# A change to a kernel

A Trainium2 kernel in Tile. Each change is traced through the code before it is run; then its result is given, and at the end why.

## The inputs

From the reference program:

~~~python
D_MODEL = 1024
BATCH = 1
SEQ = 4096
DEPTH = 1
HEAD_DIM = 64
GROUP_W = D_MODEL // 4
HEADS_PER_MIXER = GROUP_W // HEAD_DIM
MIX_W = 4 * GROUP_W
NORM_EPS = 1e-6
GDN_CONV = 4
GDN_CHUNK = 64
SGU_CHUNK = 128
SGU_LN_EPS = 1e-5
SC_CONV = 3
RW_DECAY_LORA = 64
RW_AAA_LORA = 64
RW_GATE_LORA = 128
RW_GN_EPS = 64e-5
RW_IN_W = 3 * GROUP_W + RW_DECAY_LORA + RW_AAA_LORA + RW_GATE_LORA
IN_SIZES = (3 * GROUP_W, GROUP_W, HEADS_PER_MIXER, HEADS_PER_MIXER, GROUP_W, GROUP_W,
            GROUP_W, GROUP_W, GROUP_W, RW_IN_W)
IN_W = sum(IN_SIZES)
N_GROUPS = 8
EXPERTS_PER_GROUP = 8
N_EXPERTS = N_GROUPS * EXPERTS_PER_GROUP
TOP_K = 2
D_EXPERT = 256
MOE_BLOCK = 128
kernel_name = "hybrid_headgroup_gdn_sgu_conv_rwkv7_hmoe"
F32 = jnp.float32
~~~

The reference program's inputs, by name, type and shape:

~~~text
x: float32 [1, 4096, 1024]
c: float32 [1, 1024]
ada_w: float32 [1, 1024, 6144]
ada_b: float32 [1, 6144]
mix_norm_g: float32 [1, 1024]
ffn_norm_g: float32 [1, 1024]
w_in: float32 [1, 1024, 3336]
w_out: float32 [1, 1024, 1024]
gdn_conv_w: float32 [1, 4, 768]
gdn_a_log: float32 [1, 4]
gdn_dt_bias: float32 [1, 4]
gdn_norm_g: float32 [1, 64]
sgu_ln_g: float32 [1, 256]
sgu_ln_b: float32 [1, 256]
sgu_w: float32 [1, 4, 128, 128]
sgu_b: float32 [1, 4, 128]
sc_conv_w: float32 [1, 3, 256]
rw_mu: float32 [1, 1024]
rw_w0: float32 [1, 256]
rw_w_up: float32 [1, 64, 256]
rw_a0: float32 [1, 256]
rw_a_up: float32 [1, 64, 256]
rw_g_up: float32 [1, 128, 256]
rw_k_k: float32 [1, 256]
rw_k_a: float32 [1, 256]
rw_r_k: float32 [1, 4, 64]
rw_gn_g: float32 [1, 256]
rw_gn_b: float32 [1, 256]
moe_w_group: float32 [1, 1024, 8]
moe_b_group: float32 [1, 8]
moe_w_router: float32 [1, 1024, 64]
moe_b_router: float32 [1, 64]
moe_w_gate: float32 [1, 64, 1024, 256]
moe_w_up: float32 [1, 64, 1024, 256]
moe_w_down: float32 [1, 64, 256, 1024]
final_norm_g: float32 [1024]
~~~

## The kernel

This version passes the check below. Parts that the changes do not touch are left out, as marked.

~~~python
import heapq
import math
from contextlib import ExitStack, nullcontext
import concourse.bass as bass
import concourse.tile as tile
from concourse import mybir
F32 = mybir.dt.float32
F32R = mybir.dt.float32r
BF = mybir.dt.bfloat16
I32 = mybir.dt.int32
U32 = mybir.dt.uint32
AF = mybir.ActivationFunctionType
# ... lines 13 to 16 left out
D = 1024
KT = 8
TB = 512
TM = 256
CH = 64
CB = TM // CH
DN = 2 * 2 * CB * 65 * CH
XN = 2 * 2 * CB * 2 * 32 * 32
HALF = [slice(0, 64), slice(64, 128)]
# ... lines 26 to 29 left out
def tp(tc, name, bufs=1, **k):
# ... lines 31 to 33 left out
class Trunk:
# ... lines 35 to 74 left out
    def act(self, out, in_, func, bias=0.0, scale=1.0, accum_out=None):
# ... lines 76 to 79 left out
        if func not in CHEAP and self.act_load is not None:
            ins = getattr(i, "ins", i)
            self.tc.add_manual_dep(ins, self.act_load.name, NOSYNC, reason="table order")
            self.act_cur.append(ins)
        return i
    def consts(self):
        nc, A = self.nc, self.A
        cp = self.cp = self.ctx.enter_context(tp(self.tc, "cp", 1))
        self.dram = self.ctx.enter_context(self.tc.tile_pool(name="dram", bufs=1, space=DRAM))
        def aff(name, shape, fill, keep, tests):
            t = cp.tile(shape, F32, name=name)
            nc.gpsimd.memset(t, keep)
            for pattern, base, cm, op in tests:
                nc.gpsimd.affine_select(t, t, pattern=pattern, compare_op=op, fill=fill, base=base,
                                        channel_multiplier=cm)
            return t
        self.ident = aff("ident", [128, 128], 0.0, 1.0, [([[1, 128]], 0, -1, ALU.is_equal)])
        self.tri2 = cp.tile([128, 128], F32, name="tri2")
        nc.vector.memset(self.tri2, 0.0)
        for s in HALF:
            nc.vector.memset(self.tri2[s, s], 1.0)
        self.sum2 = cp.tile([128, 128], F32R, name="sum2")
        nc.vector.tensor_copy(self.sum2, self.tri2)
        nc.gpsimd.affine_select(self.tri2, self.tri2, pattern=[[1, 128]], compare_op=ALU.is_ge, fill=0.0,
                                base=0, channel_multiplier=-1)
        self.eps = {}
    def parts(self, pool, x, bufs):
        hi, lo = (pool.tile([128, 512], F32R, name="sum" + n, tag="sumh", bufs=bufs) for n in "hl")
        x = x.rearrange("p h t -> p (h t)")
        self.act(hi, x, AF.Copy)
        self.nc.vector.tensor_tensor(lo, x, hi.bitcast(F32), op=ALU.subtract)
        return hi, lo
    def sums(self, ps, x):
        for i in range(2):
            self.nc.tensor.matmul(ps.rearrange("p h t -> p (h t)"), self.sum2, x[i], start=not i, stop=bool(i))
    def const_col(self, v):
        if v not in self.eps:
            t = self.cp.tile([128, 1], F32, name=f"cc{len(self.eps)}")
            self.nc.vector.memset(t, v)
            self.eps[v] = t
        return self.eps[v]
    def col(self, pool, src, n, name):
        t = pool.tile([128, n], F32, name=name)
        self.nc.sync.dma_start(t, src.rearrange("(n p) -> p n", p=128))
        return t
    def row(self, pool, src, n, name):
        t = pool.tile([128, n], F32, name=name)
        self.nc.sync.dma_start(t, bass.AP(tensor=src.tensor, offset=src.offset, ap=[[0, 128], [1, n]]))
        return t
    def rsqrt_small(self, pool, x, eps, scale, tag):
        nc = self.nc
        shape = list(x.shape)
        v = pool.tile(shape, F32, name=tag + "v", tag=tag + "v")
        nc.vector.tensor_scalar(v, x, scale, eps, op0=ALU.mult, op1=ALU.add)
        r = pool.tile(shape, F32, name=tag + "r", tag=tag + "r")
        self.use_set(LNEXP)
        self.act(r, v, AF.Ln)
        self.act(r, r, AF.Exp, scale=-0.5)
        t = pool.tile(shape, F32, name=tag + "t", tag=tag + "t")
        nc.vector.tensor_tensor(t, r, r, op=ALU.mult)
        nc.vector.tensor_tensor(t, t, v, op=ALU.mult)
        nc.vector.tensor_scalar(t, t, -0.5, 1.5, op0=ALU.mult, op1=ALU.add)
        nc.vector.tensor_tensor(r, r, t, op=ALU.mult)
        return r
    def ada_begin(self, pool, psum, ptag):
        nc, A = self.nc, self.A
        self.cact = self.cp.tile([128, KT], F32, name="cact")
        nc.sync.dma_start(self.cact, A["c"].rearrange("o (k p) -> p (o k)", p=128))
        self.use_set(SILU)
        self.act(self.cact, self.cact, AF.Silu)
        self.one_c = self.cp.tile([128, 1], F32, name="one_c")
        nc.vector.memset(self.one_c, 1.0)
        v = pool.tile([128, 128], F32, name="adav", tag="jk")
        nc.sync.dma_start(v[0:2 * KT], A["ada_b"][0, 0:2 * D].rearrange("(n p) -> n p", p=128))
        nc.sync.dma_start(v[2 * KT:3 * KT], A["mix_norm_g"][0].rearrange("(n p) -> n p", p=128))
        ps = psum.tile([128, 512], F32, name="adap", tag=ptag)
        nc.tensor.transpose(ps[:, :3 * KT], v[0:3 * KT], self.ident[0:3 * KT, 0:3 * KT])
        self.adab = pool.tile([128, 3 * KT], F32, name="adab")
        nc.vector.tensor_copy(self.adab, ps[:, :3 * KT])
        self.modd = self.dram.tile([6, D], F32, name="modd")
    def ada_step(self, pool, j, k, hp=None):
        nc, A = self.nc, self.A
        V = nc.vector
        if k == 0:
            self.ada_acc = pool.tile([128, D], F32, name="adaa", tag="adaa", bufs=2)
        m = 512 if hp else D
        for c in range(0, D, m):
            w = hp.tile([128, m], F32R, name="adaw", tag="hsl").bitcast(F32) if hp else pool.tile([128, m], F32, name="adaw", tag="hx", bufs=6)
            nc.sync.dma_start(w, A["ada_w"][0, k * 128:k * 128 + 128, j * D + c:j * D + c + m])
            acc = self.ada_acc[:, c:c + m]
            if k == 0:
# ... lines 171 to 184 stand in the diff
                              row[0:1].rearrange("o (q k) -> o q k", k=KT))
        else:
            nc.sync.dma_start(self.modd[j:j + 1], row[0:1])
    def mod_row(self, pool, j):
        t = pool.tile([128, D], F32, name=f"modr{j}")
        self.nc.sync.dma_start(t, self.modd[j][None, :].to_broadcast([128, D]))
        return t
    def h_setup(self, pool, hp, psum, ptag):
        nc = self.nc
        mod = self.cp.tile([128, 2, KT], F32, name="mod")
        for j in range(2):
            for k in range(KT):
                self.ada_step(pool, j, k, hp)
            ps = psum.tile([128, 512], F32, name="adap", tag=ptag)
            for q in range(KT):
                nc.tensor.matmul(ps[:, q:q + 1], self.ada_acc[:, q * 128:q * 128 + 128], self.one_c, start=True, stop=True)
            nc.vector.tensor_tensor(mod[:, j, :], ps[:, 0:KT], self.adab[:, j * KT:j * KT + KT], op=ALU.add)
        self.hsh, self.hsc = mod[:, 0, :], mod[:, 1, :]
        nc.vector.scalar_tensor_tensor(self.hsc, self.hsc, 1.0, self.adab[:, 2 * KT:], op0=ALU.add, op1=ALU.mult)
        self.hs_hi = self.dram.tile([self.NT, KT, 128, TB], F32, name="hs_hi")
        self.hs_lo = self.dram.tile([self.NT, KT, 128, TB], F32, name="hs_lo")
    def h_rows(self, pool, t):
        nc, A = self.nc, self.A
        x = A["x"][0]
        ss = pool.tile([128, 4], F32, name="hss", tag="hss", bufs=2)
        xs = []
        for q in range(4):
            xt = pool.tile([128, D], F32, name="hx", tag="hx", bufs=6)
            r0 = t * TB + q * 128
            nc.sync.dma_start(xt, x[r0:r0 + 128, :])
            jk = pool.tile([128, D], BF, name="hjk", tag="jk")
            self.act(jk, xt, AF.Square, accum_out=ss[:, q:q + 1])
            xs.append(xt)
        return xs, ss
    def h_norm(self, pool, xs, ss):
        r = self.rsqrt_small(pool, ss, 1e-6, 1.0 / D, "hr")
        for q in range(4):
            self.nc.vector.tensor_scalar(xs[q], xs[q], r[:, q:q + 1], None, op0=ALU.mult)
    def h_make(self, pool, hp, psum, ptag, t, xs, h):
        nc = self.nc
        for k in range(KT):
            ps = psum.tile([128, 512], F32, name="hps", tag=ptag)
            for q in range(4):
                nc.tensor.transpose(ps[:, q * 128:(q + 1) * 128], xs[q][:, k * 128:(k + 1) * 128], self.ident)
            f = pool.tile([128, TB], F32, name="hf", tag="hf", bufs=2)
            self.act(f, ps, AF.Identity, bias=self.hsh[:, k:k + 1], scale=self.hsc[:, k:k + 1])
            hi = hp.tile([128, TB], F32R, name="hhi", tag="hsl")
            nc.vector.tensor_copy(hi, f)
            lo = hp.tile([128, TB], F32R, name="hlo", tag="hsl")
            nc.vector.tensor_tensor(lo, f, hi.bitcast(F32), op=ALU.subtract)
            nc.gpsimd.dma_start(self.hs_hi[t, k], hi.bitcast(F32))
            self.h_ins = nc.gpsimd.dma_start(self.hs_lo[t, k], lo.bitcast(F32)).ins
            h[0].append(hi)
            h[1].append(lo)
            yield
    def h_load(self, hp, t, go=lambda f: f()):
        n = TB // TM
        s = slice((t % n) * TM, (t % n) * TM + TM)
        xs = [hp.tile([128, KT, TM], F32R, name=nm, tag=nm) for nm in ("hhi", "hlo")]
        for k in range(0, KT, 2):
            for x, src in zip(xs, (self.hs_hi, self.hs_lo)):
                go(lambda x=x, src=src, k=k: self.nc.sync.dma_start(
                    x[:, k:k + 2, :].bitcast(F32), src[t // n, k:k + 2, :, s].rearrange("k p t -> p k t")))
        return [[x[:, k, :] for k in range(KT)] for x in xs]
    def h_next(self, hp, t, gen):
        loads = []
        if t + 1 < len(self.seq) and t + 1 != self.S // TM:
            self.hl.append(self.h_load(hp, self.seq[t + 1], loads.append))
        for i, x in enumerate(gen):
            if i >= 9 and i % 2 and loads:
                loads.pop(0)()
            yield x
        for f in loads:
            f()
    def fill_load(self, i, names, wp, hp, raw):
        yield from self.conv_load(names, wp, raw)
        if self.seq[self.S // TM:]:
            self.hl.append(self.h_load(hp, self.conv_at[i]))
        yield
    def h_raw(self, hp):
# ... lines 265 to 270 left out
    def w_tiles(self, pool, n, name):
        w = []
        for g in range((n + 255) // 256):
            m = min(n - 256 * g, 256)
            w.append([pool.tile([128, KT, m], F32R, name=f"{name}{g}{x}") for x in ("h", "l")])
# ... lines 276 to 314 left out
    def inv_setup(self, pool):
# ... lines 316 to 319 left out
        for i in range(2):
# ... lines 321 to 323 left out
            self.xds.append(xd)
# ... lines 325 to 331 left out
        for i in range(2):
            self.xb.append(pool.tile([128, 2 * CB, CH], F32, name=f"xb{i}"))
# ... lines 334 to 346 left out
        with self.tc.high_priority(offset=PRI):
# ... lines 348 to 416 left out
    def rwkv_setup(self, wp, hp, pool):
# ... lines 418 to 426 left out
        self.w0 = self.row(pool, A["rw_w0"][0], 256, "w0")
# ... lines 428 to 446 left out
        for n in ("rw_gn_g", "rw_gn_b"):
# ... lines 448 to 450 left out
            self.gn.append(x)
# ... lines 452 to 460 left out
        for i in range(2):
            dp = pool.tile([128, 2, CB, CH + 1], F32, name=f"rdp{i}")
            nc.vector.memset(dp[:, :, :, 0:1], 1.0)
            self.rdp.append(dp)
# ... lines 465 to 473 left out
        self.act(dst, ps, AF.Copy, scale=self.omu[:, c:c + 1])
# ... lines 475 to 511 left out
        ps = P()
# ... lines 513 to 523 left out
        ps = P()
# ... lines 525 to 552 left out
        ps = P()
        self.sums(ps, parts)
        rs = T("rrs")
        self.act(rs, ps, AF.Ln, bias=self.const_col(1e-12))
# ... lines 557 to 563 left out
        ps = P()
# ... lines 565 to 571 left out
        self.act(di, ps, AF.Exp, scale=-1.0)
# ... lines 573 to 587 left out
        ps = P()
# ... lines 589 to 595 left out
    def rwkv_gram(self, pool, psum, t):
# ... lines 597 to 602 left out
        for c in range(CB):
            pgs = [psum.tile([128, 2, 2, CH], F32, name="pg", tag="pg") for _ in HALF]
            for hp in range(2):
                for pg, rows in zip(pgs, HALF):
                    nc.tensor.matmul(pg[:, hp].rearrange("p a t -> p (a t)"),
                                     st["L"][rows, hp, c].rearrange("p a t -> p (a t)"),
                                     st["R"][rows, hp, c].rearrange("p a t -> p (a t)"), start=True, stop=True)
            for par in range(2):
                nc.vector.tensor_tensor(g4[c][:, :, par], pgs[par],
                                        self.gmask[:, None].to_broadcast([128, 2, 2, CH]), op=ALU.mult)
                rows = HALF[par]
                nc.vector.tensor_copy(N[rows, c], g4[c][rows, :, par, 0, :])
# ... lines 615 to 617 left out
        for c in range(CB):
            dc = st["dc"][:, :, c - 1] if c else self.sts[t - 1]["dc"][:, :, CB - 1] if t else None
            for par in range(2):
                rows = HALF[par]
                a = g4[c][rows, :, par, 0, :]
                if dc is None:
                    nc.gpsimd.tensor_copy(a, R[rows, :, c, 0, :])
                else:
                    nc.gpsimd.tensor_tensor(a, R[rows, :, c, 0, :], dc[rows, :, None].to_broadcast([64, 2, CH]), op=ALU.mult)
# ... lines 627 to 670 left out
            py = psum.tile([128, 2, 64], F32, name="py", tag="py")
# ... lines 672 to 740 left out
        ps = psum.tile([128, CB, 2, CH], F32, name="pbig", tag="inv")
# ... lines 742 to 748 left out
        ps = psum.tile([128, 2, TM], F32, name="pbig", tag="inv")
# ... lines 750 to 779 left out
    def first_setup(self, wp, pool, rawp, psum, ptag):
        nc, A = self.nc, self.A
        self.mix_setup(pool, 6, 2)
        self.lng = self.row(pool, A["sgu_ln_g"][0], 256, "lng")
        self.lnb = self.row(pool, A["sgu_ln_b"][0], 256, "lnb")
# ... lines 785 to 794 left out
        ps = psum.tile([128, 4, 128], F32, name="wsp", tag=ptag)
# ... lines 796 to 803 left out
        self.alog = self.row(self.cp, A["gdn_a_log"][0], 4, "alog")
        self.dtb = self.row(self.cp, A["gdn_dt_bias"][0], 4, "dtb")
        self.gab = self.cp.tile([128, self.S // 128, 8], F32, name="gab")
    def first_tile(self, pool, psum, t, h, norm, make):
# ... lines 808 to 817 left out
        for s in range(4):
# ... lines 819 to 831 left out
            vf.append(g)
        us = []
        for hp in range(2):
# ... lines 835 to 838 left out
            us.append(u)
        r = self.rsqrt_small(pool, mv[:, :, 1], 1e-5, 1.0, "fr")
        norm()
# ... lines 842 to 846 left out
        for c in range(2):
            ps = P()
            for _ in self.project_g(ps, self.f_x, h, c * 128):
                if c and not has_conv:
                    next(make, 0), next(make, 0)
            d = T(f"fx{c}", 1)
            self.rwkv_shift(d, ps, c)
            xx.append(d)
# ... lines 855 to 868 left out
        if has_conv:
            lora()
            P1 = lambda: P()[:, None, :]
            for hp in range(2):
                n = 0
                for _ in self.short_conv(T, P1, self.f_c, h, slice(hp, hp + 1), tk):
                    n += 1
                    if hp and n > 8:
                        next(make, 0), next(make, 0)
        for _ in make:
# ... lines 879 to 893 left out
    def short_conv(self, T, P, w, h, hs, tk):
# ... lines 895 to 897 left out
        shape = (128, nh, n)
        def project(g):
            ps = P()
            for i in range(nh):
                yield from self.project_g(ps[:, i], w, h, 256 * g + (hs.start + i) * 128)
                if i < nh - 1:
                    yield
            return ps
        ps = yield from project(2)
        hx = T("fhx", 1, shape)
        self.act(hx, ps, AF.Copy)
        yield
        ps = yield from project(1)
        y = T("fy", 1, shape)
        V.tensor_tensor(y, ps, hx, op=ALU.mult)
        o = T("fco", 2, shape)
        for i in range(nh):
            wc = lambda j: self.scw[:, hs.start + i, j:j + 1]
            yc = self.yc[:, hs.start + i]
            self.act(o[:, i], y[:, i], AF.Copy, scale=wc(2))
            for j in range(2):
                d = 2 - j
                V.scalar_tensor_tensor(o[:, i, d:n], y[:, i, 0:n - d], wc(j), o[:, i, d:n], op0=ALU.mult, op1=ALU.add)
                V.scalar_tensor_tensor(o[:, i, 0:d], yc[:, j:2], wc(j), o[:, i, 0:d], op0=ALU.mult, op1=ALU.add)
            V.tensor_copy(yc, y[:, i, n - 2:n])
        yield
        ps = yield from project(0)
        V.tensor_tensor(o, o, ps, op=ALU.mult)
        nc.gpsimd.dma_start(self.oT[4 + hs.start:4 + hs.stop, :, tk].rearrange("h p t -> p h t"), o)
        yield
    def conv_load(self, names, pool, raw):
        w = [None] * 3
        for g, nm in zip((2, 1, 0), names):
            w[g] = [pool.tile([128, KT, 256], F32R, name=nm + x) for x in "hl"]
            self.w_load(w[g], raw, 2048, self.A["w_in"][0], 1544 + 256 * g)
            yield
        self.cvw = w
    def fill(self, i, P, wp, hp, T, psum):
        n, m = self.S // TM, self.conv_at[i + 1] - self.conv_at[i]
        self.seq = list(range(n)) + list(range(self.conv_at[i], self.conv_at[i + 1]))
        if not m:
            return []
        names = [("gd", "rw")[i] + x for x in "102"]
        raw = self.h_raw(hp)
        parts = [(lambda: self.fill_load(i, names, wp, hp, raw), [n + x for x in P["load"]])]
        for t in range(m):
            a, b = (n + P["at"][t + j] for j in range(2))
            parts.append((lambda t=t: self.h_next(hp, n + t, self.conv_fill(i, T, psum, t)), spread(a, b, 24)))
        return parts
    def conv_fill(self, i, T, psum, t):
        P = lambda: psum.tile([128, 2, TM], F32, name="pbig", tag="big")
        s = self.conv_at[i] + t
        yield from self.short_conv(T, P, self.cvw, self.hl[self.S // TM + t], slice(0, 2), slice(s * TM, s * TM + TM))
    def first(self):
        tc, A = self.tc, self.A
        with ExitStack() as c:
            pool_ = lambda n, b=1, **k: Pool(c.enter_context(tp(tc, n, b, **k)), n, b)
            wp, hp, pool, hw = pool_("f_w"), pool_("f_h", 18), pool_("f"), pool_("f_hw")
            psum = BufPsum(pool_("f_ps", space=PSUM), {"big": 6, "ada": 2})
            raw = lambda: hw.tile([128, D], F32, name="wraw", tag="hx", bufs=6)
            self.ada_begin(hw, psum, "ada")
            xs, ss = self.h_rows(hw, 0)
            self.h_norm(hw, xs, ss)
            self.f_sv = [wp.tile([128, KT, 264], F32R, name=f"sv{x}") for x in ("h", "l")]
            self.f_su, self.f_x, self.f_c = (self.w_tiles(wp, n, nm) for n, nm in ((256, "su"), (256, "lx"), (768, "cv")))
            w = A["w_in"][0]
            self.h_setup(hw, hp, psum, "ada")
            raw2 = lambda: hp.tile([128, TB], F32R, name="wraw2", tag="hsl").bitcast(F32)
            self.w_load(self.f_sv, raw2, TB, w, 1288)
            self.w_load(self.f_sv, raw2, TB, w, 1024, 8, 256)
            h = [], []
            for _ in self.h_make(hw, hp, psum, "big", 0, xs, h):
                pass
            room = [("fu", 2), ("fco", 2), ("fu", 2), ("fco", 2), ("fx0", 1), ("fx1", 1), ("fy", 1), ("fhx", 1)]
            def raw3():
                n, b = room.pop(0)
                return pool.tile([128, TB], F32, name="wraw3", tag=n, bufs=b)
            self.w_load(self.f_su[0], raw3, TB, w, 1032)
            self.w_load(self.f_x[0], raw3, TB, w, 3080)
            self.first_setup(wp, pool, raw, psum, "ada")
# ... lines 978 to 983 stand in the diff
                    if t + 1 < self.NT:
# ... lines 985 to 996 stand in the diff
    def gdn_scalars(self, pool, psum):
        nc, A = self.nc, self.A
        V = nc.vector
        NT = self.S // 128
        alog, dtb = self.alog, self.dtb
        room = []
        for g, b in (("go", 2), ("go", 2), ("gsq2", 1), ("gE", 2)):
            x = pool.tile([128, 4, 128], F32, name="gscr", tag=g, bufs=b)
            room += [x[:, i] for i in range(4)]
        T = lambda n: room.pop()[:, :NT * 4].rearrange("p (n h) -> p n h", h=4)
        b4 = lambda r: r[:, None, :].to_broadcast([128, NT, 4])
        x, e, w1, m, l = T("gx"), T("ge"), T("gw1"), T("gm"), T("gl")
        V.tensor_tensor(x, self.gab[:, :, 0:4], b4(dtb), op=ALU.add)
        self.act(e, x, AF.Abs)
        self.use_set(LNEXP)
        self.act(e, e, AF.Exp, scale=-1.0)
        V.tensor_scalar(w1, e, 1.0, None, op0=ALU.add)
        V.tensor_scalar(m, w1, 1.0, None, op0=ALU.is_equal)
        self.act(l, w1, AF.Ln)
        V.scalar_tensor_tensor(w1, w1, -1.0, m, op0=ALU.add, op1=ALU.add)
        V.reciprocal(w1, w1)
        V.tensor_tensor(l, l, w1, op=ALU.mult)
        V.tensor_tensor(l, l, m, op=ALU.add)
        V.tensor_tensor(l, l, e, op=ALU.mult)
        V.scalar_tensor_tensor(x, x, 0.0, l, op0=ALU.max, op1=ALU.add)
        self.act(alog, alog, AF.Exp)
        V.scalar_tensor_tensor(x, x, -1.0, b4(alog), op0=ALU.mult, op1=ALU.mult)
        bet = T("gbet")
        self.use_set(SIG)
        self.act(bet, self.gab[:, :, 4:8], AF.Sigmoid)
        ps = psum.tile([128, 512], F32, name="gps", tag="pg")
        nc.tensor.matmul(ps[:, :NT * 4], self.tri2, x.rearrange("p n h -> p (n h)"), start=True, stop=True)
        gc = T("ggc")
        V.tensor_copy(gc.rearrange("p n h -> p (n h)"), ps[:, :NT * 4])
        R = NT * 4
        rows = []
        for src in (gc, bet):
            ps = psum.tile([128, 512], F32, name="gps", tag="pg")
            nc.tensor.transpose(ps[:R, :128], src.rearrange("p n h -> p (n h)"), self.ident)
            r = room.pop().rearrange("p (c t) -> p c t", c=2)
            V.tensor_copy(r[:R].rearrange("p c t -> p (c t)"), ps[:R, :128])
            rows.append(r)
        tl = room.pop().rearrange("p (c t) -> p c t", c=2)
        V.tensor_tensor(tl[:R], rows[0][:R, :, 63:64].to_broadcast([R, 2, 64]), rows[0][:R], op=ALU.subtract)
        self.use_set(LNEXP)
        self.act(tl[:R], tl[:R], AF.Exp)
        ps = psum.tile([128, 512], F32, name="gps", tag="pg")
        nc.tensor.transpose(ps[:, :R], tl[:R].rearrange("p c t -> p (c t)"), self.ident[:R, :R])
        tlc = pool.tile([128, NT, 2, 2], F32, name="gtl")
        V.scalar_tensor_tensor(tlc.rearrange("p n h q -> p (n h q)"), ps[:, :R], -1.0, bet.rearrange("p n h -> p (n h)"),
                               op0=ALU.mult, op1=ALU.mult)
        self.tl_col = tlc
        self.gcd = None
        cols = []
        for i, r in enumerate(rows):
            d = self.dram.tile([NT, 4, 128], F32, name=f"grd{i}")
            nc.sync.dma_start(d.rearrange("n h t -> (n h) t"), r[:R].rearrange("p c t -> p (c t)"))
            if i == 0:
                self.gcd = d
            q = room.pop().rearrange("p (c t) -> p c t", c=2)
            for hp in range(2):
                for c2 in range(2):
                    o = (hp * 2 + c2) * NT
                    nc.sync.dma_start(q[o:o + NT],
                                      d[:, 2 * hp:2 * hp + 2, c2 * 64:c2 * 64 + 64])
            ps = psum.tile([128, 512], F32, name="gps", tag="pg")
            nc.tensor.transpose(ps[:, :R], q[:R].rearrange("p a t -> p (a t)"), self.ident[:R, :R])
            cc = pool.tile([128, NT, 2, 2], F32, name=f"gcol{i}")
            V.tensor_copy(cc.rearrange("p n c h -> p h c n"), ps[:, :R].rearrange("p (h c n) -> p h c n", h=2, c=2))
            cols.append(cc.rearrange("p n c h -> p (n c) h"))
        self.gc_col, self.nbe_col = cols
        V.tensor_scalar(self.nbe_col, self.nbe_col, -1.0, None, op0=ALU.mult)
    def gdn_setup(self, wp, hp, pool, psum):
        nc, A = self.nc, self.A
        raw = self.h_raw(hp)
        self.g_w = self.w_tiles(wp, 1024, "gd")
        for g in (1, 0, 2, 3):
            self.w_load(self.g_w[g], raw, 2048, A["w_in"][0], 256 * g)
        self.hl = [self.h_load(hp, 0)]
        self.aux = self.dram.tile([self.S // TM, 128, 2, TM], F32, name="gd_z")
# ... lines 1077 to 1091 left out
    def gdn_prep(self, pool, psum, t):
# ... lines 1093 to 1132 left out
        for x in (k, q):
# ... lines 1134 to 1136 left out
            sqs.append(self.parts(pool, sq, 4))
# ... lines 1138 to 1162 left out
        ps = P()
# ... lines 1164 to 1268 left out
        ps = psum.tile([128, 2, TM], F32, name="pbig", tag="inv")
# ... lines 1270 to 1272 left out
        V.scalar_tensor_tensor(z, ps, self.ng, z, op0=ALU.mult, op1=ALU.mult)
# ... lines 1274 to 1294 left out
    def out_room(self, pool):
        nc, S = self.nc, self.S
        self.h2d = self.dram.tile([S, D], F32, name="h2d")
        self.acc = self.dram.tile([S + 128, D], F32, name="acc")
        z = pool.tile([128, 256], F32, name="zrow")
        nc.vector.memset(z, 0.0)
        for x in (self.acc,):
            nc.gpsimd.dma_start(x[S:S + 128, :].rearrange("p (a b) -> p a b", b=256),
                                z[:, None, :].to_broadcast([128, D // 256, 256]))
# ... lines 1304 to 1312 left out
    def out_setup(self, wp, rawp, pool, psum):
        nc, A = self.nc, self.A
        S = self.S
        self.o_w = [[wp.tile([128, KT, 512], F32R, name=f"wo{g}{x}") for x in ("h", "l")] for g in range(2)]
        raw = lambda: rawp.tile([128, D], F32, name="wraw", tag="ox", bufs=6)
        for g in range(2):
            for o in (0, 256):
                self.w_load(self.o_w[g], raw, D, A["w_out"][0], 512 * g + o, 256, o)
        self.gtm, self.shf, self.scf = (self.mod_row(pool, j) for j in (2, 3, 4))
        g = self.row(pool, A["ffn_norm_g"][0], D, "ffng")
# ... lines 1323 to 1363 left out
    def route(self, pool, psum, b, lg):
# ... lines 1365 to 1396 left out
        for k, i in enumerate((i1, i2)):
# ... lines 1398 to 1401 left out
            ohs.append(o)
# ... lines 1403 to 1405 left out
        ps = psum.tile([128, 512], F32, name="rkp", tag="rk")
# ... lines 1407 to 1418 left out
        for k, i in enumerate((i1, i2)):
# ... lines 1420 to 1426 left out
            for q in range(M):
# ... lines 1428 to 1433 left out
                self.lst_ins.append(ins)
    def out_load(self, pool, t, ks):
        nc = self.nc
        for k in ks:
# ... lines 1438 to 1443 left out
            self.om.setdefault(t, []).append((hi, lo))
    def out_dense(self, pool, psum, n):
# ... lines 1446 to 1454 left out
        x = pool.tile([128, D], F32, name="ox", tag="ox", bufs=6)
# ... lines 1456 to 1471 left out
        nc.gpsimd.dma_start(self.acc[r0:r0 + 128, :], x)
        ss = pool.tile([128, 1], F32, name="oss", tag="oss", bufs=2)
        jk = pool.tile([128, D], BF, name="ojk", tag="ojk")
        self.act(jk, x, AF.Square, accum_out=ss)
        r = self.rsqrt_small(pool, ss, 1e-6, 1.0 / D, "or")
        y = pool.tile([128, D], F32, name="oy", tag="oy", bufs=3)
# ... lines 1478 to 1519 left out
    def moe_raw(self, rp, e):
# ... lines 1521 to 1523 left out
        if e < 64:
            for h in range(2):
                for n in ("moe_w_gate", "moe_w_up"):
                    g.append(room())
                    nc.sync.dma_start(g[-1].rearrange("p (k n) -> p k n", k=4),
                                      A[n][0, e].rearrange("(p k) n -> p k n", p=128)[:, 4 * h:4 * h + 4, :])
        if e > 0:
            for f in range(2):
                d.append(room())
# ... lines 1533 to 1559 left out
    def moe_g(self, psum, w, x, tag="mgu", mid=None):
# ... lines 1561 to 1563 left out
        ps = psum.tile([128, 512], F32, name="mgu", tag=tag)
        for k in range(KT):
            if mid is not None and k == KT // 2:
                mid()
# ... lines 1568 to 1584 left out
    def moe_d(self, pool, psum, w, h, tg, tag, bufs):
# ... lines 1586 to 1588 left out
        y = pool.tile([128, D], F32, name="my", tag=tag, bufs=bufs)
# ... lines 1590 to 1598 left out
        nc.gpsimd.indirect_dma_start(out=self.acc, out_offset=bass.IndirectOffsetOnAxis(ap=tg[:, 0:1], axis=0),
# ... lines 1600 to 1626 left out
    def moe(self):
        nc, tc, S = self.nc, self.tc, self.S
        V = nc.vector
        with ExitStack() as c:
# ... lines 1631 to 1637 left out
            more = [pool.tile([128, D], F32, name=f"mxg{i}") for i in range(3)]
# ... lines 1639 to 1648 left out
            def split_d(e, f):
                if f == 0:
                    wd[e] = self.moe_w(wp, "md", 2, D)
                self.moe_split_d(wd[e], raws[e + 1][1][f], f)
            def fetch_x(e):
                if e < 64:
                    xgs[e] = pool.tile([128, D], F32, name="mxg", tag="mxg", bufs=2)
# ... lines 1656 to 1668 left out
            with tc.manual_schedule(engines=ENGINES):
# ... lines 1670 to 1680 left out
                for e in range(64):
# ... lines 1682 to 1689 left out
                    ps = self.moe_g(psum, wg[e], x, mid=lambda: h.append(turn(pend)) if pend else None)
# ... lines 1691 to 1701 left out
                    with tc.If(n > 128, label=f"e{e}"):
# ... lines 1703 to 1709 left out
                        with tc.If(n > 256, label=f"f{e}"):
# ... lines 1711 to 1716 left out
                            with tc.If(n > 384):
# ... lines 1718 to 1722 left out
                                with tc.If(n > 512):
                                    with tc.For_i(512, n, 128) as i:
                                        ix = pool.tile([128, 2], I32, name="mix", tag="mix")
                                        nc.sync.dma_start(ix, self.lst[bass.ds(i + e * S, 128), :])
                                        xg = pool.tile([128, D], F32, name="mxr", tag="mv")
# ... lines 1728 to 1739 left out
    def final(self):
        nc, tc = self.nc, self.tc
        with tp(tc, "fin", 1) as pool:
            fg = self.row(pool, self.A["final_norm_g"], D, "fing")
            for t in range(self.NT):
                ss = pool.tile([128, 4], F32, name="nss", tag="nss", bufs=2)
                xs = []
                for q in range(4):
                    r0 = t * TB + q * 128
                    x = pool.tile([128, D], F32, name="nx", tag="nx", bufs=32)
                    nc.sync.dma_start(x, self.acc[r0:r0 + 128, :])
                    jk = pool.tile([128, D], BF, name="njk", tag="njk", bufs=2)
                    self.act(jk, x, AF.Square, accum_out=ss[:, q:q + 1])
                    xs.append(x)
                r = self.rsqrt_small(pool, ss, 1e-6, 1.0 / D, "nr")
# ... lines 1755 to 1772 left out
        self.pool, self.bufs = pool, bufs
    def tile(self, shape, dt, name, tag):
        return self.pool.tile(shape, dt, name=name, tag=tag, bufs=self.bufs.get(tag, 1))
class Pool:
    def __init__(self, pool, name, bufs):
        self.pool, self.name, self.bufs = pool, name, bufs
    def tile(self, shape, dt, name, tag=None, bufs=None):
        tag = tag or name
        kw = {"bufs": bufs} if bufs else {}
        return self.pool.tile(shape, dt, name=name, tag=tag, **kw)
# ... lines 1783 to 1793 left out
def kernel(**inputs):
# ... lines 1795 to 1801 left out
    for name in _INS:
        a = _np.ascontiguousarray(inputs[name])
        arrays[f"in_{name}_dram"] = a
        args.append(nc.dram_tensor(f"in_{name}_dram", a.shape, _mybir.dt.from_np(a.dtype), kind="ExternalInput").ap())
    for i, (shape, dtype) in enumerate(_OUTS):
        dt = _mybir.dt.from_np(_np.dtype(dtype))
        args.append(nc.dram_tensor(f"out_{i}_dram", shape, dt, kind="ExternalOutput").ap())
# ... lines 1809 to 1813 left out
~~~

## The check

Each version is built for the chip and then run in the instruction-level simulator with its race detector on. The run must end, and the outputs must be finite and agree with the reference within bounds. A version can fail by a data race, a semaphore race, a deadlock, NaN or inf, wrong values, a read of memory that it has not written, or a refusal by the build. The simulator fills memory that was never written with NaN and refuses most reads of bytes that still belong to an earlier tile. Tile gives a tile its slot at its first write; tiles of one tag take their slots in the order in which the code first writes them, while other ready work may be reordered; a deadlock over slots is found when the kernel is built.

## Change 1, to the kernel above

~~~diff
--- before.py
+++ after.py
@@ -171,14 +171,14 @@
                 V.tensor_scalar(acc, w, self.cact[:, 0:1], None, op0=ALU.mult)
             else:
                 V.scalar_tensor_tensor(acc, w, self.cact[:, k:k + 1], acc, op0=ALU.mult, op1=ALU.add)
-    def ada_row(self, pool, psum, j, ptag):
+    def ada_row(self, pool, psum, j, ptag, acc):
         nc, A = self.nc, self.A
-        row = pool.tile([128, D], F32, name="adar", tag="adaa", bufs=2)
+        row = pool.tile([128, D], F32, name="adar", tag="hx", bufs=6)
         nc.sync.dma_start(row[0:1], A["ada_b"][0:1, j * D:j * D + D])
         for n in range(2):
             s = slice(n * 512, n * 512 + 512)
             ps = psum.tile([128, 512], F32, name="adap", tag=ptag)
-            nc.tensor.matmul(ps[0:1], self.one_c, self.ada_acc[:, s], start=True, stop=True)
+            nc.tensor.matmul(ps[0:1], self.one_c, acc[:, s], start=True, stop=True)
             nc.vector.tensor_tensor(row[0:1, s], row[0:1, s], ps[0:1], op=ALU.add)
         if j == 3:
             nc.sync.dma_start(self.modd[j:j + 1].rearrange("o (k q) -> o q k", k=KT),
@@ -978,6 +978,7 @@
             for g in (2, 1, 0):
                 self.w_load(self.f_c[g], raw, D, w, 1544 + 256 * g)
             n = -(-4 * KT // (self.NT - 1))
+            todo = []
             with tc.manual_schedule(engines=PE):
                 for t in range(self.NT):
                     norm, make, h1 = (lambda: None), iter(()), ([], [])
@@ -985,12 +986,14 @@
                         xs, ss = self.h_rows(hw, t + 1)
                         norm = lambda xs=xs, ss=ss: self.h_norm(hw, xs, ss)
                         make = self.h_make(hw, hp, psum, "big", t + 1, xs, h1)
+                    rows, todo = todo, []
                     for i in range(n * t, min(n * t + n, 4 * KT)):
                         j, k = 2 + i // KT, i % KT
                         self.ada_step(hw, j, k)
                         if k == KT - 1:
-                            self.ada_row(hw, psum, j, "ada")
-                    self.first_tile(pool, psum, t, h, norm, make)
+                            todo.append((j, self.ada_acc))
+                    mid = lambda norm=norm, rows=rows: (norm(), [self.ada_row(hw, psum, j, "ada", x) for j, x in rows])
+                    self.first_tile(pool, psum, t, h, mid, make)
                     if t == 1:
                         self.out_room(hw)
                     h = h1
~~~

### Trace

1. The diff in order.
 - `ada_row` gains `acc`. Its `row` moves from tag "adaa" (bufs 2) to tag "hx" (bufs 6), still `[128, D]` F32 from `hw`.
 - The matmul's moving operand becomes `acc[:, s]` instead of `self.ada_acc[:, s]`.
 - `todo = []` is set before the tile loop.
 - Inside the loop, `rows, todo = todo, []`; at `k == KT - 1` the pair `(j, self.ada_acc)` is queued.
 - `mid` calls `norm()` and then `ada_row` for the queued rows. `first_tile` receives `mid` as its `norm` argument.

2. Trip counts. S = 4096 and TB = 512 give NT = 8. Then n = -(-32 // 7) = 5, and 4*KT = 32.
 - t=0 runs i = 0..4, t=1 runs 5..9, t=2 runs 10..14, t=3 runs 15..19, t=4 runs 20..24, t=5 runs 25..29, t=6 runs 30..31, and t=7 runs nothing, since range(35, 32) is empty.
 - j=2 ends at i=7 (t=1), j=3 at i=15 (t=3), j=4 at i=23 (t=4), j=5 at i=31 (t=6).
 - The rows are therefore traced in t=2 (j=2), t=4 (j=3), t=5 (j=4) and t=7 (j=5).
 All four rows are emitted and none is left in `todo` after the last trip.

3. Does `mid` always run, and with the right values? In `first_tile`, `norm()` stands at the same indent as `r = self.rsqrt_small(pool, mv[:, :, 1], 1e-5, 1.0, "fr")`, so it is unconditional. At t=7 `norm` is `(lambda: None)`, and the list of rows is still evaluated. `norm` and `rows` are bound as defaults, so the later rebinding cannot reach them. The tile `x` is the object captured at k=7, so `self.ada_acc` moving on to the next j changes nothing. `norm()` comes before the transposes of `make`, which are first advanced in the loops below it, as they were earlier.

4. Operands. `one_c` is [128,1] and `acc[:, s]` is [128,512] F32. The output `ps[0:1]` is 512 fp32, one 2 KiB bank, with start and stop both True. The Trainium skill's PSUM page limits one matmul to one bank, and this fits. The following add has one PSUM input and one SBUF input, `row[0:1, s]`, both starting at partition 0. VectorE may take one input from PSUM by that page. The row is written by DMA into `row[0:1]` before the add, and only `row[0:1]` is read afterwards. No unwritten partition is read.

5. Tag "adaa" now holds only accumulators, two slots. Slot history: j=0 and j=1 are finished in `h_setup`, read by its matmuls. j=2 is first written at i=0 (slot A, say), j=3 at i=8 in t=1 (slot B), while j=2 still waits for its row in t=2. j=4 is first written at i=16 in t=3, after row 2's matmuls in t=2 code, so slot A can come free. j=5 is first written at i=24 in t=4, and it needs slot B. Row 3's matmul, the last reader of slot B, is traced in t=4's `first_tile`, after i=24 in the code.

6. Question: does that backward wait close a cycle? The j=5 write is `V.tensor_scalar(acc, w, self.cact[:, 0:1], None, op0=ALU.mult)`. It waits for the release of acc 3, which comes when row 3's two matmuls have read it. Those matmuls need: acc 3 complete (i=15, done in t=3); an "ada" bank (two buffers); and the earlier PE instructions of t=4, since `tc.manual_schedule(engines=PE)` by its name fixes the tensor queue. The definition of `PE` is among the lines left out. Those earlier projections need PSUM evacuations on other engines. None of the printed ones reads acc 5. Vector work other than the blocked write may be scheduled past it, so the write is placed only once the slot is free. Row 3's second matmul needs the second "ada" buffer, and the evacuating add needs the row tile. The cycle exists only if the row tile itself cannot get a slot, which is the "hx" question.

7. Tag "hx" in t=4, in first-write order: four `xt` for tile 5 from `h_rows`, `adaw` for i=20, 21, 22, 23, 24, then `adar` for j=3. Six slots. The `xt` four are held until `make` transposes them, which is traced after `norm()`. Two slots remain.
 - w20 to w23 pass through the two slots, each freed by its accumulate into acc 4, which already owns slot A.
 - w24 takes one slot and stays, because its reader is the blocked j=5 write.
 - w23 frees the other, and `adar` takes it.
 So the row's load goes, both matmuls and both adds run, the row is stored to `modd` and freed. Acc 3 is released, the j=5 write runs, and w24 is freed. The chain takes 4 + 1 + 1 = 6 slots exactly.

8. Other trips for "hx". t=2: four `xt`, w10..w14 (acc 3 owns its slot, all flow), then row 2. t=5: four `xt` for tile 6, w25..w29 into acc 5, then row 4, which reads acc 4. t=7: no `xt` (t+1 = 8) and no `adaw`, only row 5. The `xt` of t=5 follow row 3 in the tag; row 3 is freed by its store, and the t=4 `make` frees four more. `make` is drained by `for _ in make` before that trip's code ends, so no later tile is needed by it.

9. PSUM. "ada" keeps two banks beside six "big". The matmuls now sit in the middle of `first_tile`. Whether a left-out line there holds an "ada" tile across `norm()` is not printed, and the verdict does not rest on it. Each "ada" tile in `ada_row` is read by its own add and released, and the Tile dependencies order the PE write against the VectorE read, which is what the skill's bank-collision rule asks for.

10. DRAM ordering and space. `modd[j]` is written in t=2, 4, 5 and 7; `mod_row(pool, j)` for j = 2, 3, 4 is read in `out_setup`, behind tracked dependencies on the same DRAM tile. Row 5 is written in t=7, before `first` ends. No tag grows: "adaa" still has two [128, D] F32 slots and "hx" still six.

11. Weighing. No race, bad operand or wrong index appeared. The riskiest access is acc 5's first write in t=4, ahead in code of the read that frees its slot. It closes because row 3's matmuls depend on nothing behind acc 5. A hang remains the possible failure, should a left-out line or the vector queue's ordering tie them together. The forecast is a pass.

Verdict before the run: it passes the check (chance of passing: 75 in 100).

### Result

The version passed the check. It also gave the right result on a Trainium2 chip.

## Why change 1 passed

A near version deadlocked:

~~~text
DeadlockException: Deadlock detected!
Tile adar_3097 (needed by I-3098, InstDMACopy from kernel.py::177) is waiting for a slot of tag 'adaa' of pool 'f_hw' (bufs=2); all of that tag's slots are held by adaa_2422, adaa_2888.
Tile hx_3799 (needed by I-3800, InstDMACopy from kernel.py::214) is waiting for a slot of tag 'hx' (without tag= or offset=, a tile's tag is its name) of pool 'f_hw' (bufs=6); all of that tag's slots are held by hx_3326, hx_3330, hx_3334, hx_3338, hx_3791, hx_3795.
Tile adap_3564 (needed by I-3565, InstMatmult from kernel.py::181) is waiting for a slot of tag 'ada' of pool 'f_ps' (bufs=2); all of that tag's slots are held by adap_3099, adap_3102.
[cut]
~~~

From that version to this one:

~~~diff
--- before.py
+++ after.py
@@ -174,5 +174,5 @@
     def ada_row(self, pool, psum, j, ptag, acc):
         nc, A = self.nc, self.A
-        row = pool.tile([128, D], F32, name="adar", tag="adaa", bufs=2)
+        row = pool.tile([128, D], F32, name="adar", tag="hx", bufs=6)
         nc.sync.dma_start(row[0:1], A["ada_b"][0:1, j * D:j * D + D])
         for n in range(2):
~~~

The place most likely to break is row 3, traced in t=4. By then tag "adaa" (bufs 2) is wanted by acc 4 (first written at i=16, t=3) and acc 5 (i=24, t=4). Both come before row 3 in code order.

In the near version the row is a third claimant: "adar_3097 … is waiting for a slot of tag 'adaa'", held by adaa_2422 and adaa_2888. By code order these are likely acc 4 and acc 5. Acc 4 is freed only by row 4's matmuls in t=5. Likely the first of these is the one needing adap_3564, and it waits for an "ada" slot held by adap_3099 and adap_3102. Those are likely row 3's banks, which wait for their adds into the row that has no slot. That closes the cycle. The "hx" wait is likely a consequence, with later `xt` loads queued behind undrained tiles.

Here `row = pool.tile([128, D], F32, name="adar", tag="hx", bufs=6)` takes the row out of "adaa". Row 3's matmuls read acc 3 and need no row, so acc 5 gets its slot. The row finds an "hx" slot beside four `xt` and w24, so the adds drain "ada". The deciding rule, slots given at first write in code order within a tag, is stated with the check.

The trace in hindsight. The forecast was right. Steps 6 and 7 decided it: acc 5 waits only on row 3's matmuls, and 4 + 1 + 1 = 6 "hx" slots suffice. Recounting i=16 in t=3, i=24 in t=4 and the row trips 2, 4, 5, 7 agrees with the code. Step 6 leans on the left-out definition of `PE`, and step 9 leaves open a left-out line that might hold an "ada" tile across `norm()`. The pass settles, for the build and the run, the hang that step 11 kept open. The trace did not name the cycle through acc 4 and the two "ada" banks that the old tag would have closed.

To carry over. When a consumer is deferred past the next producer's first write, list each tag's first writes in code order and check that the consumer's result tile does not need a slot freed only by a later consumer that waits on the same PSUM buffers.
